# A change to a kernel

A Trainium2 kernel in Tile. Each change is traced through the code before it is run; then its result is given, and at the end why.

## The inputs

From the reference program:

~~~python
D_MODEL = 1024
BATCH = 1
SEQ = 1024
DEPTH = 1
CTX_LEN = 256
GRID_W = 64
SSD_HEADS = 16
SSD_HEAD_DIM = 64
D_SSD = SSD_HEADS * SSD_HEAD_DIM
SSD_GROUPS = 2
SSD_HEADS_PER_GROUP = SSD_HEADS // SSD_GROUPS
D_STATE = 128
CONV_W = 5
CHUNK = 128
D_XBC = D_SSD + 2 * SSD_GROUPS * D_STATE
ATTN_Q_HEADS = 16
ATTN_KV_HEADS = 4
HEAD_DIM = 64
GQA_GROUP = ATTN_Q_HEADS // ATTN_KV_HEADS
D_ATTN = ATTN_Q_HEADS * HEAD_DIM
ROPE_THETA = 10000.0
Q_BLOCK = 128
D_MIX = D_SSD + D_ATTN
OFF_Z = 0
OFF_Q = OFF_Z + D_SSD
OFF_XBC = OFF_Q + D_ATTN
OFF_DT = OFF_XBC + D_XBC
OFF_K = OFF_DT + 2 * SSD_HEADS
OFF_V = OFF_K + ATTN_KV_HEADS * HEAD_DIM
D_IN_PROJ = OFF_V + ATTN_KV_HEADS * HEAD_DIM
MOE_GROUPS = 4
EXPERTS_PER_GROUP = 4
N_EXPERTS = MOE_GROUPS * EXPERTS_PER_GROUP
TOP_K_IN_GROUP = 2
D_EXPERT = 256
F32 = jnp.float32
D_MIX_2 = D_MODEL
D_POOL = D_MIX_2 // 2
D_SSM = D_MIX_2 - D_POOL
POOL_WINDOWS = (2, 4, 8, 16)
N_POOL_GROUPS = len(POOL_WINDOWS)
SSM_GROUP = 16
def setup_inputs(seed=0):
    out = dict(first_inputs(seed))
    for name, value in second_inputs(seed + 1).items():
        if name != "x":
            out[name + "_2"] = value
    return out
def setup_inputs(seed=0):
    import zlib
    import numpy as np
    out = dict(_drawn_inputs(seed))
    spreads = {}
    factors = {'ctx': 8.0,
     'c_ctx': 6.806,
     'b_mod': 4.61,
     'conv_b': 8.0,
     'd_skip': 200.0,
     'ssd_norm_g': 8.0,
     'q_norm_g': 8.0,
     'k_norm_g': 8.0,
     'ln1_b': 9.574,
     'b_rg': 49.357,
     'b_re': 64.0,
     'ln2_b': 20.367,
     'norm_mix_2': 6.107,
     'pool_scale_2': 6.838,
     'lam_re_2': 64.0,
     'lam_im_2': 41.408,
     'log_dt_2': 42.48,
     'b_re_2': 58.16,
     'b_im_2': 58.6,
     'c_re_2': 57.392,
     'c_im_2': 57.776,
     'b_glu_2': 200.0,
     'norm_ffn_2': 16.274,
     'norm_final_2': 22.495}
    for name, (base, spread) in spreads.items():
        noise = np.random.default_rng([zlib.crc32(name.encode()), seed]).standard_normal(out[name].shape)
        drawn = base * np.exp(spread * noise) if base else spread * noise
        out[name] = __import__('jax').numpy.asarray(drawn.astype(out[name].dtype))
    for name, factor in factors.items():
        out[name] = (out[name] * factor).astype(out[name].dtype)
    return out
~~~

## The kernel

This version passes the check below. Parts that the changes do not touch are left out, as marked.

~~~python
import math
from contextlib import ExitStack
import numpy as np
import concourse.bass as bass
import concourse.tile as tile
from concourse import mybir
BF = mybir.dt.bfloat16
F = mybir.dt.float32
R = mybir.dt.float32r
I32 = mybir.dt.int32
U32 = mybir.dt.uint32
AF = mybir.ActivationFunctionType
# ... lines 13 to 21 left out
NB = L // 128
# ... lines 23 to 98 left out
class Kernel:
# ... lines 100 to 107 left out
    def rsqrt(self, pool, out, v, tag, shape, split=False):
        nc = self.nc
        s = pool.tile(shape, F, name=tag + "s")
        nc.scalar.activation(s, v, AF.Sqrt)
        def rest():
            r = pool.tile(shape, F, name=tag + "r")
            nc.vector.reciprocal(r, s)
            t = pool.tile(shape, F, name=tag + "t")
            nc.vector.tensor_mul(t, r, r)
            nc.vector.tensor_mul(t, t, v)
            nc.vector.tensor_scalar(t, t, -0.5, 1.5, op0=OP.mult, op1=OP.add)
            nc.vector.tensor_mul(out, r, t)
        return rest if split else rest()
# ... lines 121 to 187 left out
    def conditioned(self, sm, s5_steps, zp, whp, wlp, wsp, toks):
        nc, tc, A = self.nc, self.tc, self.A
        V, P = nc.vector, nc.gpsimd
# ... lines 191 to 197 left out
        with es:
# ... lines 199 to 207 left out
            for k in range(8):
# ... lines 209 to 228 left out
                for v, sl, E in ((0, slice(S, mid), V), (0, slice(mid, T), P), (1, slice(0, S), P)):
                    sh, sc = mod[:, k, 0, v:v + 1], mod[:, k, 1, v:v + 1]
                    nc.scalar.activation(hH[:, k, sl], xt[:, sl], AF.Identity, bias=sh, scale=sc)
                    E.tensor_scalar(xt[:, sl], xt[:, sl], sc, sh, op0=OP.mult, op1=OP.add)
# ... lines 233 to 242 left out
    def proj_tok(self, sm):
# ... lines 244 to 252 left out
        with es:
# ... lines 254 to 339 left out
            def heads(ps, n, tab, tb):
# ... lines 341 to 360 left out
                rr = tp.tile([128, 8], F, name="nr")
                self.rsqrt(tp, rr[:, :n], v[:, :n], "n", [128, n])
                V.tensor_mul(o3, o3, rr[:, :n].unsqueeze(2).to_broadcast([128, n, 64]))
# ... lines 364 to 585 left out
        st = room[32:64, 256:2304]
# ... lines 587 to 589 left out
    def ssd(self):
        nc, tc, A = self.nc, self.tc, self.A
        V, P = nc.vector, nc.gpsimd
# ... lines 593 to 595 left out
        with es:
# ... lines 597 to 681 left out
            def gains(n):
                i, hq = divmod(n, 4)
                V.tensor_mul(E[n], E[n], cbm[:, i, hq // 2, :].unsqueeze(1).to_broadcast([128, 4, 128]))
# ... lines 685 to 715 left out
            with tc.manual_schedule(engines={ET.PE, ET.DVE, ET.Pool}):
# ... lines 717 to 726 left out
                gains(0)
# ... lines 728 to 737 left out
                for n in range(N + 4):
# ... lines 739 to 774 left out
                    if n + 1 < N:
                        gains(n + 1)
# ... lines 777 to 801 left out
        st = sp.tile([128, n], F, name="wst")
# ... lines 803 to 809 left out
        st = self.wo_st[k] = self.wo_s.tile([128, D], F, name="wst")
# ... lines 811 to 813 left out
        g, st = self.off["ssd_norm_g"][0] + k, self.wo_st.pop(k)
        h, l = self.wo_w[k] = [hp.tile([128, D], R, name="wh") if hp else self.wo_y.tile([128, D], R, name=f"y{2 * k + i}") for i in range(2)]
        nc.scalar.activation(h, st, AF.Copy, scale=self.vcol[:, g:g + 1])
# ... lines 817 to 819 left out
    def ssd_normal(self, t, z):
# ... lines 821 to 827 left out
        ss, r = (self.wo_l.tile([128, 2], F, name=n) for n in ("ss", "rs"))
# ... lines 829 to 833 left out
        root = self.rsqrt(self.wo_l, r, ss, "wo", [128, 2], split=True)
# ... lines 835 to 851 left out
    def wout_ssd(self):
        nc, tc, A = self.nc, self.tc, self.A
        V, P = nc.vector, nc.gpsimd
# ... lines 855 to 909 left out
    def attention(self):
# ... lines 911 to 916 left out
        with es:
# ... lines 918 to 925 left out
            P, split, pvs, bank = {}, {}, {}, {}
# ... lines 927 to 986 left out
            def transposes(n):
# ... lines 988 to 994 left out
                split[n] = pt, wp.tile([128, 4, 128], R, name="ph", bufs=4), wp.tile([128, 4, 128], R, name="pl", bufs=4)
            def high(n):
                if n in split:
                    nc.scalar.copy(split[n][1], split[n][0])
            def low(n):
                if n in split:
                    V.tensor_sub(split[n][2], split[n][0], split[n][1])
            def values(n):
# ... lines 1003 to 1009 left out
                _, ph, pl = split[n]
# ... lines 1011 to 1013 left out
            def evacuate(n):
                g = n // NBT
                b, j = divmod(g, 4)
                pv = pvs[g]
                lo, hi = wp.tile([64, 512], F, name="lo", bufs=1), wp.tile([64, 512], F, name="hi", bufs=1)
                nc.scalar.copy(lo, pv[64:])
                nc.scalar.copy(hi, pv[:64])
                r = lambda t: t.rearrange("p (a e q) -> p a e q", a=2, e=2)
                for e in range(2):
                    nc.gpsimd.tensor_add(oT[b][64 * e:64 * e + 64, 2 * j:2 * j + 2, :], r(hi)[:, :, e, :], r(lo)[:, :, e, :])
            with tc.manual_schedule(engines={ET.PE, ET.Activation, ET.DVE, ET.Pool}):
                for s in range(-AHEAD, NBT * NG):
# ... lines 1026 to 1036 left out
                    if last:
                        evacuate(s)
# ... lines 1039 to 1041 left out
    def wout_attn(self):
        nc, tc, A = self.nc, self.tc, self.A
        V, P = nc.vector, nc.gpsimd
# ... lines 1045 to 1048 left out
        with es:
# ... lines 1050 to 1087 left out
            split, us, norm = {}, {}, {}
            def columns(t):
                lh, ll = split[t] = wp.tile([128, 8, 128], R, name="lh"), wp.tile([128, 8, 128], R, name="ll")
# ... lines 1091 to 1093 left out
            def product(t, n):
                lh, ll = split[t]
# ... lines 1096 to 1102 left out
                    st[t] = wp.tile([128, 2, 6], F, name="st")
# ... lines 1104 to 1107 left out
            def sums(t, n):
                V.bn_stats(st[t][:, n, :], us[t][:, 512 * n:512 * n + 512])
            def scales(t):
                sc, nb = norm[t] = self.ln_scale(wp, st[t])
# ... lines 1112 to 1126 left out
            def normal(t):
                u, x1 = us[t], self.xs[:, t, :]
                sc, nb = norm[t]
                nc.scalar.activation(u, u, AF.Identity, bias=nb, scale=sc)
                hm = wp.tile([128, D], F, name="hm")
                E = P if t == NB - 1 else V
                E.tensor_mul(hm, u, gg)
                E.tensor_add(hm, hm, bb)
                nc.sync.dma_start(self.h_dram[128 * t:128 * t + 128, :], hm)
                if t == NB - 1:
                    nc.scalar.activation(x1, u, AF.Copy, scale=ALPHA)
                    P.tensor_mul(x1, x1, lg1)
                else:
                    V.scalar_tensor_tensor(x1, u, ALPHA, lg1, op0=OP.mult, op1=OP.mult)
                P.tensor_add(x1, x1, lb1)
                nc.sync.dma_start(self.u[128 * t:128 * t + 128, :], x1)
# ... lines 1143 to 1146 left out
            with tc.manual_schedule(engines={ET.PE, ET.Activation, ET.DVE, ET.Pool}):
                for t in range(NB):
                    if t:
# ... lines 1150 to 1153 left out
                        sums(t - 1, 1)
# ... lines 1155 to 1158 left out
                        normal(t - 1)
                    gated(t, 0)
                    sums(t, 0)
# ... lines 1162 to 1167 left out
                sums(t, 1)
                scales(t)
                logits(t)
                normal(t)
# ... lines 1172 to 1175 left out
    def ln_scale(self, wp, st):
        V = self.nc.vector
        mv = wp.tile([128, 2], F, name="mv")
        V.bn_aggr(mv, st)
        v = wp.tile([128, 1], F, name="lv")
        V.tensor_scalar(v, mv[:, 1:2], 1e-5, None, op0=OP.add)
        sc = wp.tile([128, 1], F, name="lsc")
        self.rsqrt(wp, sc, v, "ln", [128, 1])
        nb = wp.tile([128, 1], F, name="lnb")
        V.scalar_tensor_tensor(nb, mv[:, 0:1], -1.0, sc, op0=OP.mult, op1=OP.mult)
        return sc, nb
    def route(self):
        nc, tc, A = self.nc, self.tc, self.A
        V, P = nc.vector, nc.gpsimd
# ... lines 1190 to 1338 left out
    def moe(self):
        nc, tc, A = self.nc, self.tc, self.A
        V, P = nc.vector, nc.gpsimd
# ... lines 1342 to 1489 left out
    def s5_prepare(self, cp, s5_es, pps):
        nc, tc, A = self.nc, self.tc, self.A
        V, P = nc.vector, nc.gpsimd
# ... lines 1493 to 1614 left out
                    for q in range(2):
                        yield
                        pk = pps[0].tile([128, 4, 128], F, name="tp", bufs=2)[:16]
                        for j in range(4):
                            g = 8 * q2 + 4 * q + j
                            for i in range(2):
                                nc.tensor.matmul(pk[:, j, :], bb[rows, i, g, :], CA[rows, i, g, 0:8, :], start=(i == 0), stop=(i == 1))
                        nc.scalar.copy(K[:, 4 * q:4 * q + 4, :], pk)
                    gs = slice(16 * q2 + g2, 16 * q2 + 16, 2)
                    dg = cp.tile([16, 8, 16], F, name="s5g")
                    V.tensor_mul(dg, dd[:, gs].unsqueeze(2).to_broadcast([16, 8, 16]),
                                 self.ident[:16, :16].unsqueeze(1).to_broadcast([16, 8, 16]))
                    V.tensor_add(K[:, :, 0:16], K[:, :, 0:16], dg)
                    for j in range(8):
                        nc.scalar.dma_start(self.s5_k[16 * j:16 * j + 16, gs, 16 * j:], K[:, :, 0:128 - 16 * j])
    def rms_part(self, wp, x, junk, ss, last):
        nc = self.nc
        p = wp.tile([128, 1], F, name="rp", bufs=4)
        nc.scalar.activation(junk, x, AF.Square, accum_out=p)
        if not last:
            nc.vector.tensor_scalar(ss, p, 1.0 / D, 1e-6, op0=OP.mult, op1=OP.add)
            return
        v, r = wp.tile([128, 1], F, name="rv", bufs=2), wp.tile([128, 1], F, name="rr", bufs=2)
        nc.vector.tensor_scalar(v, p, 1.0 / D, ss, op0=OP.mult, op1=OP.add)
        self.rsqrt(wp, r, v, "rr", [128, 1])
        return r
    def mixer_load(self, i, j, st):
        st = st.rearrange("p (k c) -> p k c", k=4)
        self.nc.sync.dma_start(st, self.A["w_in_2"][i, 4 * j:4 * j + 4].rearrange("k p c -> p k c"))
        return st
    def mixer_split(self, j, st):
        nc = self.nc
        o = self.off["norm_mix"][0]
        out = []
        for k in range(4):
            gm = self.vcol[:, o + 4 * j + k:o + 4 * j + k + 1]
            h, l = self.w2p.tile([128, 512], R, name="wh"), self.w2p.tile([128, 512], R, name="wl")
            nc.scalar.activation(h, st[:, k, :], AF.Copy, scale=gm)
            nc.vector.scalar_tensor_tensor(l, st[:, k, :], gm, h, op0=OP.mult, op1=OP.subtract)
            out.append((h, l))
        return out
    def split_T(self, pp, x, hT, lT, t, bufs=None):
        nc = self.nc
        for i in range(2):
            pt = pp.tile([128, 4, 128], F, name="tp", **({"bufs": bufs} if bufs else {}))
            for j in range(4):
                k = 4 * i + j
                nc.tensor.transpose(pt[:, j, :], x[:, 128 * k:128 * k + 128], self.ident)
            s = (slice(None), slice(4 * i, 4 * i + 4), slice(128 * t, 128 * t + 128))
            nc.scalar.copy(hT[s], pt)
            nc.vector.tensor_sub(lT[s], pt, hT[s])
    def second(self):
        nc, tc, A = self.nc, self.tc, self.A
        if self.stages < 8:
            self.w2_es.close()
            return
        V, P = nc.vector, nc.gpsimd
        self.x2 = self.dram.tile([NB, 128, D], F, name="x2")
        h_es, y_es, z_es = ExitStack(), ExitStack(), ExitStack()
        yp = y_es.enter_context(tc.tile_pool(name="ycat", bufs=1, side="right", reuse_waits="tile"))
        self.yc = yp.tile([128, 8, L], F, name="yc")
        hp = h_es.enter_context(tc.tile_pool(name="h2", bufs=1, reuse_waits="tile"))
        hH, hL = (hp.tile([128, NB, 8, 128], R, name=f"h2{c}") for c in "HL")
        rb = hp.tile([128, L], F, name="rb")
        zp = z_es.enter_context(tc.tile_pool(name="ssm_z", bufs=1, side="right", reuse_waits="tile"))
        Z = zp.tile([128, 32, 128], F, name="Z")
        es = ExitStack()
        with es:
            pool = lambda name, bufs=1, **kw: es.enter_context(tc.tile_pool(name=name, bufs=bufs, reuse_waits="tile", **kw))
            wp, pp = pool("l2_w", 1), pool("l2_ps", 2, space=PS)
            u, x2 = (d.rearrange(r, t=8) for d, r in ((self.u[:], "(c t) d -> t c d"), (self.x2[:].rearrange("b p d -> (b p) d"), "(c t) d -> t c d")))
            rs = wp.tile([128, NB], F, name="rs")
            xs = [wp.tile([128, D], F, name=f"x{t}") for t in range(NB)]
            lg2, lb2 = (wp.tile([128, D], F, name=n) for n in ("lg2", "lb2"))
            for i, x in enumerate((lg2, lb2)):
                row = A["ln2"][i:i + 1]
                nc.scalar.dma_start(x, bass.AP(tensor=row.tensor, offset=row.offset, ap=[[0, 128]] + list(row.ap[1:])))
            for t in range(NB):
                nc.sync.dma_start(xs[t], u[t])
            one = lambda n, bufs=2: wp.tile([128, 1], F, name=n, bufs=bufs)
# ... lines 1695 to 1706 stand in the diff
                if fast:
                    V.scalar_tensor_tensor(x, x, mean, lg2, op0=OP.subtract, op1=OP.mult)
                    rest()
                    V.scalar_tensor_tensor(x, x, sc, lb2, op0=OP.mult, op1=OP.add)
                else:
                    rest()
                    nb = one("nb")
                    V.scalar_tensor_tensor(nb, mean, -1.0, sc, op0=OP.mult, op1=OP.mult)
                    nc.scalar.activation(x, x, AF.Identity, bias=nb, scale=sc)
            def gains(t):
                x = xs[t]
                V.tensor_mul(x, x, lg2)
                P.tensor_add(x, x, lb2)
            def columns(t):
                for i in range(2):
                    pt = pp.tile([128, 4, 128], F, name="tp")
                    for j in range(4):
                        k = 4 * i + j
                        nc.tensor.transpose(pt[:, j, :], xs[t][:, 128 * k:128 * k + 128], self.ident)
                    s = slice(4 * i, 4 * i + 4)
                    nc.scalar.copy(hH[:, t, s, :], pt)
                    V.tensor_sub(hL[:, t, s, :], pt, hH[:, t, s, :])
            def squares(t):
# ... lines 1730 to 1736 stand in the diff
                    mm[t] = pp.tile([128, 512], F, name="mm", bufs=4)
                for k in ks:
                    self.mm3(mm[t], hH[:, t, k, :], hL[:, t, k, :], *self.w2[k], k == 0, k == 7)
            def evacuate(t):
                nc.scalar.activation(Z[:, :, 16 * t:16 * t + 16], mm[t].rearrange("p (g h) -> p g h", h=16), AF.Copy, scale=rs[:, t:t + 1])
            with tc.manual_schedule(engines={ET.PE, ET.DVE, ET.Activation, ET.Pool}):
                sums(0)
                normal(0, True)
# ... lines 1745 to 1766 stand in the diff
                pr = pp.tile([128, 512], F, name="tp")
                for j in range(4):
                    t = 4 * i + j
                    dg = wp.tile([128, 128], F, name="dg", bufs=2)
                    P.tensor_scalar(dg, self.ident, rs[:, t:t + 1], 0.0, op0=OP.mult, op1=OP.add)
                    nc.tensor.matmul(pr[:, 128 * j:128 * j + 128], self.ones, dg, start=True, stop=True)
                nc.scalar.copy(rb[:, 512 * i:512 * i + 512], pr)
            self.dump("x2", self.x2[:])
        if self.stages < 9:
            z_es.close()
            h_es.close()
            self.w2_es.close()
            y_es.close()
            return
        self.mixers(hH, hL, rb, Z, h_es, z_es)
        self.out2(y_es)
    def mixers(self, hH, hL, rb, Z, h_es, z_es):
        nc, tc, A = self.nc, self.tc, self.A
        V, P = nc.vector, nc.gpsimd
        vc, off = self.vcol, self.off
        es = ExitStack()
        s_es = ExitStack()
        sp = s_es.enter_context(tc.tile_pool(name="ssm_s", bufs=1, side="right", reuse_waits="tile"))
        U = Z
        LT = [self.yc[:, 4 + q, :].rearrange("p (g n) -> p g n", g=8) for q in range(4)]
        for q in range(4):
            nc.sync.dma_start(LT[q], self.s5_k[:, 8 * q:8 * q + 8, :])
        E = sp.tile([128, 2, 16, 129], F, name="E")
        pa = sp.tile([128, 2, 17, 16], F, name="pa")
        nai = sp.tile([128, 2, 16], F, name="nai")
        V.memset(E[:, :, :, 0:1], 0.0)
        nc.sync.dma_start(pa, self.s5_a[:])
        for i, j in enumerate((1, 16)):
            V.tensor_scalar(nai[:, i, :], pa[:, 1, j, :], -1.0, None, op0=OP.mult)
        man = ExitStack()
        with es, man:
            pool = lambda name, bufs=1, **kw: es.enter_context(tc.tile_pool(name=name, bufs=bufs, reuse_waits="tile", **kw))
            pp = pool("mx_ps", 1, space=PS)
            cp = pool("pl_c", 1, side="right")
            with tc.tile_pool(name="w2s", bufs=1, reuse_waits="tile") as ip:
                w2 = [w for j in range(2) for w in self.mixer_split(j, self.mixer_load(0, j, ip.tile([128, 2048], F, name="wst")))]
                rc = self.row(cp, "rc", A["pool_rc"], 64)
                wpl = ip.tile([128, 4, 128], F, name="wpl")
                nc.sync.dma_start(wpl, A["w_pool"])
                wph, wpll = cp.tile([128, 4, 128], R, name="wph"), cp.tile([128, 4, 128], R, name="wpll")
                nc.scalar.copy(wph, wpl)
                self.psub(wpll, wpl, wph)
                IT = [ip.tile([128, 16, 128], F, name=f"IT{i}") for i in range(2)]
                for i in range(2):
                    nc.sync.dma_start(IT[i], self.s5_in[i])
                man.enter_context(tc.manual_schedule(engines={ET.PE, ET.DVE, ET.Pool}))
                for q in range(8):
                    pt = pp.tile([128, 4, 128], F, name="tp", bufs=4)
                    for j in range(4):
                        g = 4 * q + j
                        nc.tensor.transpose(pt[:, j, :], Z[:, g, :], self.ident)
                    nc.scalar.copy(U[:, 4 * q:4 * q + 4, :], pt)
                for q in range(4):
                    for i in range(2):
                        pt = pp.tile([128, 4, 128], F, name="tp", bufs=4)
                        for j in range(4):
                            gp = 4 * q + j
                            for g2 in range(2):
                                r = slice(64 * g2, 64 * g2 + 64)
                                nc.tensor.matmul(pt[r, j, :], IT[i][:, gp, r], U[:, 2 * gp + g2, :], start=True, stop=True, tile_position=(0, 64 * g2))
                        (nc.scalar.copy if i else V.tensor_copy)(E[:, i, 4 * q:4 * q + 4, 1:129], pt)
            pw = pool("pl_w", 1, side="right")
            CA = []
            def load_ca(q, pool):
                CA.append(pool.tile([128, 2, 4, 128], F, name=f"CA{q}"))
                nc.sync.dma_start(CA[q], self.s5_out[:, :, 4 * q:4 * q + 4, :].rearrange("i p g n -> p i g n"))
            load_ca(0, pw)
            us = [self.yc[:, g, :] for g in range(4)]
            psums = {}
            def project(g, n):
                ps = psums[n] = pp.tile([128, 512], F, name="mm", bufs=4)
                o, t = slice(128 * g, 128 * g + 128), slice(4 * n, 4 * n + 4)
                for k in range(8):
                    self.mm3(ps, w2[k][0][:, o], w2[k][1][:, o], hH[:, t, k, :], hL[:, t, k, :], k == 0, k == 7)
            def scaled(g, n):
# ... lines 1847 to 2119 left out
~~~

## The check

Each version is built for the chip and then run in the instruction-level simulator with its race detector on. The run must end, and the outputs must be finite and agree with the reference within bounds. A version can fail by a data race, a semaphore race, a deadlock, NaN or inf, wrong values, a read of memory that it has not written, or a refusal by the build. The simulator fills memory that was never written with NaN and refuses most reads of bytes that still belong to an earlier tile. Tile gives a tile its slot at its first write; tiles of one tag take their slots in the order in which the code first writes them, while other ready work may be reordered; a deadlock over slots is found when the kernel is built.

## Change 1, to the kernel above

~~~diff
--- before.py
+++ after.py
@@ -1695,12 +1695,12 @@
             nm, rq = {}, {}
             def sums(t):
                 x = xs[t]
-                st, mv, v, sc = wp.tile([128, 2, 6], F, name="st", bufs=2), wp.tile([128, 2], F, name="mv", bufs=3), one("v"), one("sc", 3)
+                st, mv, v, sc = wp.tile([128, 2, 6], F, name="st", bufs=2), wp.tile([128, 2], F, name="mv", bufs=4), one("v", 4), one("sc", 4)
                 for n in range(2):
                     V.bn_stats(st[:, n, :], x[:, 512 * n:512 * n + 512])
                 V.bn_aggr(mv, st)
                 V.tensor_scalar(v, mv[:, 1:2], 1e-5, None, op0=OP.add)
-                nm[t] = mv[:, 0:1], sc, self.rsqrt(wp, sc, v, f"ln{t % 2}", [128, 1], split=True)
+                nm[t] = mv[:, 0:1], sc, self.rsqrt(wp, sc, v, f"ln{t % 4}", [128, 1], split=True)
             def normal(t, fast):
                 x = xs[t]
                 mean, sc, rest = nm[t]
@@ -1730,7 +1730,7 @@
                 sq, p, v = wp.tile([128, D], F, name="sq"), one("p"), one("rv")
                 nc.scalar.activation(sq, xs[t], AF.Square, accum_out=p)
                 V.tensor_scalar(v, p, 1.0 / D, 1e-6, op0=OP.mult, op1=OP.add)
-                rq[t] = self.rsqrt(wp, rs[:, t:t + 1], v, "rr", [128, 1], split=True)
+                rq[t] = self.rsqrt(wp, rs[:, t:t + 1], v, f"rr{t % 2}", [128, 1], split=True)
             mm = {}
             def product(t, ks):
                 if ks[0] == 0:
@@ -1745,22 +1745,29 @@
                 sums(1)
                 columns(0)
                 normal(1, True)
+                squares(0)
                 sums(2)
+                sums(3)
                 for t in range(NB):
                     product(t, range(4))
-                    squares(t)
+                    if t:
+                        evacuate(t - 1)
+                    if t + 3 < NB:
+                        normal(t + 3, False)
+                    if t + 4 < NB:
+                        sums(t + 4)
                     if t + 1 < NB:
                         columns(t + 1)
+                        squares(t + 1)
                     if t == 0:
+                        rq[0]()
                         normal(2, True)
-                    rq[t]()
-                    if 2 < t + 2 < NB:
-                        gains(t + 2)
                     if t + 3 < NB:
-                        sums(t + 3)
-                        normal(t + 3, False)
+                        gains(t + 3)
+                    if t + 1 < NB:
+                        rq[t + 1]()
                     product(t, range(4, 8))
-                    evacuate(t)
+                evacuate(NB - 1)
                 for t in range(NB):
                     nc.sync.dma_start(x2[t], xs[t])
             for i in range(2):
~~~

### Trace

1. The diff, hunk by hunk.
   - `sums`: tag `mv` goes from 3 to 4 bufs, `v` from 2 to 4, `sc` from 3 to 4; the rsqrt tags go from `ln{t % 2}` to `ln{t % 4}` (s, r, t tiles, pool bufs 1).
   - `squares`: rsqrt tags go from `rr` to `rr{t % 2}`.
   - The schedule loop: `squares(0)` and `sums(3)` move to the prologue; `evacuate` is delayed one trip; `normal(t+3, False)`, `sums(t+4)`, `squares(t+1)`, `gains(t+3)`, `rq[t+1]()` are reordered. PSUM tags touched: `tp` (2 bufs) and `mm` (4 bufs).

2. Order of work, with NB = 8 (L = 1024, NB = L // 128). Prologue: sums(0), normal(0,True), sums(1), columns(0), normal(1,True), squares(0), sums(2), sums(3).
   - t=0: product(0, 0-3); normal(3,F); sums(4); columns(1); squares(1); rq[0](); normal(2,True); gains(3); rq[1](); product(0, 4-7).
   - t=1: product(1); evacuate(0); normal(4,F); sums(5); columns(2); squares(2); gains(4); rq[2](); product(1, 4-7).
   - t=4: product; evacuate(3); normal(7,F); no sums(8); columns(5); squares(5); gains(7); rq[5](); product.
   - t=7: product; evacuate(6); product; then evacuate(7).
   Tiles normalised: 0, 1, 2 fast; 3 to 7 slow with gains. Each tile gets one path, and sums(0..7) all occur.

3. Is each tile complete before columns and squares read it? columns(2) at t=1 follows normal(2,True) at t=0. columns(3) at t=2 follows normal(3,F) and gains(3) at t=0. columns(7) at t=6 follows gains(7) at t=4. squares(t+1) follows columns(t+1). gains(t+3) follows normal(t+3,F) in the same trip. Data order is correct in code order, and Tile tracks the accesses as traced.

4. Slot lifetimes in `sums`. `nm[t]` holds mv, sc and the rsqrt closure until normal(t). Greatest overlap: after the prologue, sums 2 and 3 are pending; at t=0 normal(3) runs, then sums(4), while normal(2) is still pending: live 2 and 4. Could sums(4) need a slot held by tile 2?
   - `mv`, 4 bufs: the fifth tile (mv4) needs mv0's slot; mv0 was last read in normal(0).
   - `v`, 4 bufs: v4 takes v0's slot, whose last read is in normal(0)'s rest. The old 2 bufs would have needed v2's slot, still pending; with 4 this closes.
   - `sc`: sc4 takes sc0's, read last in normal(0).
   - `st`, 2 bufs: st is consumed inside sums at bn_aggr, so st4 only waits on st2's bn_aggr.
   - `ln0s`: sums(4) writes ln0s again after sums(0)'s was read by rest in normal(0). sums(2) uses ln2. No wait on later work.

5. Later: sums(5) at t=1 uses ln1, whose previous user was normal(1). sums(6) at t=2 uses ln2, freed by normal(2) at t=0; v6, mv6, sc6 take slots also freed. sums(7) at t=3 uses ln3, freed by normal(3) at t=0. normal(t+3) at trip t uses sums made at trip t-1 (sums(4) at t=0, normal(4) at t=1). All closed.
   The r and t tiles of each `ln` tag are allocated within rest and die there. At t=0 normal(3) runs rest with tag ln3 before normal(2) with tag ln2; distinct tags, so first-write order holds.

6. `nb`, 2 bufs: nb3 at t=0, nb4 at t=1, nb5 at t=2; nb5 waits on the ScalarE Identity of tile 3, which is earlier in code. Closes.

7. `squares` slots. squares(0) is in the prologue; squares(1) at t=0 comes before rq[0](). Tag `rr0s` belongs to 0, `rr1s` to 1. With the former single `rr`, squares(1) would write rrs while rq[0] still had to read it; the split by parity closes this. squares(2) at t=1 writes rr0s after rq[0] at t=0. `rv`, 2 bufs: rv0 and rv1 are both live at squares(1); squares(2) takes rv0's slot, read in rq[0]'s `tensor_mul(t, t, v)`, earlier. `p` is consumed at once by the V tensor_scalar. `sq`, 2 bufs, is written by ScalarE only.

8. rs columns: rq[t] writes `rs[:, t:t+1]`. evacuate(t) reads it. rq[0] at t=0, evacuate(0) at t=1; rq[7] runs at trip t=6, evacuate(7) after the loop. No rq is called twice, and rq[t+1] is bounded by t+1 < NB. The later `dg` reads all eight columns, all written.

9. PSUM. `mm` has 4 bufs and `tp` 2: six one-bank tiles in this pool ([128,512] fp32 is 2 KiB), counts unchanged. mm[t+1] is first written in product(t+1, 0-3) before evacuate(t) in code order, so at most two mm tiles are live; mm4 at t=4 needs mm0's slot, evacuated at t=1. Does the open group in mm[t] suffer from another `start`? The Trainium skill's PSUM page says a first_mm clears the bits of the whole bank over the quadrants written, but two live tiles have different banks. The transposes of columns(t+1) land in `tp` banks, while group mm[t] stays open across them in its own bank. No clash. Could the `tp` rotation stall? pt is read by ScalarE copy and V tensor_sub in the same call, and pt of the second half of columns(t+1) precedes nothing that it waits on.

10. Manual order as a cycle hunt, since PE, DVE, Activation and Pool keep code order. Every consumer follows its producer in code order, and each slot reuse follows the last reader in code order (steps 4 to 9). In one common linear order with only backward waits, no cycle can form. `hH`/`hL` are indexed by t, so columns(t+1) overlaps nothing in product(t).

11. In-place hazards. normal(3,F) applies ScalarE Identity in place on xs[3]; gains(3) then has V multiply and P add; squares(3) and columns(3) read. squares(0) reads xs[0] while PE has read it for columns(0): reads only. The x2 DMAs stay after the loop; code order puts them after every write to xs.

12. Space. New per-partition tiles: 1 mv, 2 v, 1 sc, six ln tiles and three rr tiles, each 4 or 8 bytes of data. With padding to 128 bytes at worst the count is 13 tiles, about 1.6 KiB. The pool's main lines are xs 32 KiB, lg2 and lb2 8 KiB, sq 4 KiB if `sq` takes bufs 1, so the growth is small. The free total depends on lines left out (`w2`, other pools) and cannot be formed. The `sq` tile takes the pool's 1 buf (`wp` is opened with 1), which corrects step 7's "2 bufs": squares(t+1) then waits for the previous ACTIVATE on the same engine, an earlier instruction, and sq is never read.

13. Operands and names. No new instruction form appears; engines are unchanged, Pool still touches only SBUF. Tag name collisions: `rr0`, `rr1` give rr0s, rr0r, rr0t; `ln2`, `ln3` likewise; `rs` is a separate name, no collision with `rr0s`.

14. Weighing. No fault was found in data order, slots, banks or arithmetic. The riskiest new access is sums(4) writing its `v` and `ln0s` while tile 2's are pending; `one("v", 4)` and `f"ln{t % 4}"` close it. The remaining doubt is the unseen SBUF total, where about 1.6 KiB is added. The forecast is that the version passes.

Verdict before the run: it passes the check (chance of passing: 88 in 100).

### Result

The version passed the check.

## Why change 1 passed

A near version deadlocked:

~~~text
DeadlockException: Deadlock detected!
Tile ln0s_18090 (needed by I-18091, InstActivation from kernel.py::111) is waiting for a slot of tag 'ln0s' (without tag= or offset=, a tile's tag is its name) of pool 'l2_w' (bufs=1); all of that tag's slots are held by ln0s_18047.
If the tiles on a line above must be live at the same time, raise bufs= for their tag or give some of them another tag.
  line 2123, in kernel: with tile.TileContext(nc) as tc:
~~~

From that version to this one:

~~~diff
--- before.py
+++ after.py
@@ -1696,10 +1696,10 @@
             def sums(t):
                 x = xs[t]
-                st, mv, v, sc = wp.tile([128, 2, 6], F, name="st", bufs=2), wp.tile([128, 2], F, name="mv", bufs=3), one("v"), one("sc", 3)
+                st, mv, v, sc = wp.tile([128, 2, 6], F, name="st", bufs=2), wp.tile([128, 2], F, name="mv", bufs=4), one("v", 4), one("sc", 4)
                 for n in range(2):
                     V.bn_stats(st[:, n, :], x[:, 512 * n:512 * n + 512])
                 V.bn_aggr(mv, st)
                 V.tensor_scalar(v, mv[:, 1:2], 1e-5, None, op0=OP.add)
-                nm[t] = mv[:, 0:1], sc, self.rsqrt(wp, sc, v, f"ln{t % 2}", [128, 1], split=True)
+                nm[t] = mv[:, 0:1], sc, self.rsqrt(wp, sc, v, f"ln{t % 4}", [128, 1], split=True)
             def normal(t, fast):
                 x = xs[t]
@@ -1731,5 +1731,5 @@
                 nc.scalar.activation(sq, xs[t], AF.Square, accum_out=p)
                 V.tensor_scalar(v, p, 1.0 / D, 1e-6, op0=OP.mult, op1=OP.add)
-                rq[t] = self.rsqrt(wp, rs[:, t:t + 1], v, "rr", [128, 1], split=True)
+                rq[t] = self.rsqrt(wp, rs[:, t:t + 1], v, f"rr{t % 2}", [128, 1], split=True)
             mm = {}
             def product(t, ks):
~~~

The rule comes from the code and the message: under `manual_schedule` a slot must be freed by work that does not queue behind its next user.

The riskiest place is `sums(4)` at t=0. It runs before `normal(2, True)`, whose `rest()` is the last reader of tile 2's `s` and `v`. `f"ln{t % 4}"` sends tile 4 to `ln0s`, whose earlier tile 0 finished in `normal(0, True)`. The tag `v` was not at risk: `normal(3, False)` runs before `sums(4)` and frees tile 3's slot.

The near version had `f"ln{t % 2}"`, so tiles 2 and 4 share `ln0s`, at bufs=1. Its message has `ln0s_18090`, needed by an InstActivation (the Sqrt of `sums(4)`), waiting on `ln0s_18047`. Counting tiles and instructions in code order, three matmuls per `mm3` assumed, the gap of 43 fits `sums(2)` to `sums(4)`. The likely cycle: that Sqrt blocks ScalarE, so the copies of `columns(1)` behind it do not run, so VectorE's `tensor_sub` waits, and `rest()` of tile 2 stands behind it.

By the code, `v` with two buffers would not block there: a tile takes any free slot of its tag, and `normal(3, False)`, ahead of `sums(4)`, has already read `v3` for the last time. The message accordingly names only `ln0s`; neither width alone was run.

On a chip. No chip run of this version is shown, and a pass in the simulator leaves that open.

The trace in hindsight. Step 4 decided it: live tiles 2 and 4, with `ln0s` given tile 0's slot; the near version's message confirms that hazard for `ln0s`. Step 4 is false in saying that two `v` buffers would have needed `v2`'s slot: `v3`'s was free, because `normal(3, False)` runs first. Step 14 therefore credits `one("v", 4)` with closing a hazard that was not there. Step 7 is false in "`sq`, 2 bufs": `sq` is made with `wp.tile([128, D], F, name="sq")` and `wp` has bufs 1; step 12 itself corrects this. The recount in step 12 holds: 4 + 6 + 3 = 13 tiles, 1664 bytes at 128 each. Step 12 left the SBUF total open because pools are left out; the pass settles that it fits. Step 7's split of `rr` is sound, but its need is not shown by any run: `rq[0]()` does not queue behind the Sqrt of `squares(1)` on VectorE.

To carry over. When a change moves a producer ahead of an earlier tile's consumer under a manual schedule, count the tiles of each tag live at that point, including the temporaries inside helpers such as `rsqrt`, and compare with that tag's bufs.
